# A change to a kernel

A Trainium2 kernel in raw Bass. Each change is traced through the code before it is run; then its result is given, and at the end why.

## The inputs

From the reference program:

~~~python
D_MODEL = 1024
BATCH = 1
SEQ = 128
DEPTH = 2
DEC_BATCH = 1
DEC_SEQ = 256
PAST_LEN = 128
GRID_W = 64
N_EVEN = (DEPTH + 1) // 2
N_ODD = DEPTH // 2
H_RET = 4
RET_DK = 128
RET_DV = 128
RET_W = H_RET * RET_DV
RET_CHUNK = 128
H_DIFF = 4
DIFF_QK = 64
DIFF_V = 128
DIFF_W = H_DIFF * DIFF_V
Q_BLOCK = 128
ROPE_BASE = 10000.0
HY_BANDS = 16
HY_EMB = 1 + 2 * HY_BANDS
HY_FH = 64
HY_DECAY_TARGET = 1e-2
HY_FAST = 0.3
HY_SLOW = 1.5
HY_SHIFT = 0.05
N_EXPERTS = 16
N_GROUPS = 4
TOP_K = 2
D_FF_EXPERT = 512
ALPHA = (2 * DEPTH) ** 0.25
BETA = (8 * DEPTH) ** -0.25
LN_EPS = 1e-5
kernel_name = 'hybrid_retention_diffattn_hyena_moe_diffusion_step'
~~~

The reference program's inputs, by name, type and shape:

~~~text
x_prompt: float32 [1, 128, 1024]
x_sample: float32 [1, 256, 1024]
cache_diff_k: float32 [1, 1, 128, 4, 128]
cache_diff_v: float32 [1, 1, 128, 4, 128]
state_ret_fwd: float32 [1, 1, 4, 128, 128]
state_ret_bwd: float32 [1, 1, 4, 128, 128]
c: float32 [1, 1024]
c_ctx: float32 [1024]
ada_w: float32 [2, 1024, 6144]
ada_b: float32 [2, 6144]
ln_w: float32 [2, 2, 1024]
ln_b: float32 [2, 2, 1024]
ev_w_in: float32 [1, 1024, 3584]
ev_w_out: float32 [1, 1024, 1024]
ret_decay_fwd: float32 [1, 4]
ret_decay_bwd: float32 [1, 4]
ret_gn_w: float32 [1, 512]
diff_lambda: float32 [1, 4, 64]
diff_subln_w: float32 [1, 128]
hy_w_in: float32 [1, 1024, 3072]
hy_conv_w: float32 [1, 3, 3072]
hy_conv_b: float32 [1, 3072]
hy_ffn_w1: float32 [1, 33, 64]
hy_ffn_b1: float32 [1, 64]
hy_ffn_w2: float32 [1, 64, 64]
hy_ffn_b2: float32 [1, 64]
hy_ffn_w3: float32 [1, 64, 2048]
hy_freq: float32 [1, 64]
hy_filter_bias: float32 [1, 1024]
hy_w_out: float32 [1, 1024, 1024]
router_w: float32 [1024, 16]
router_bias: float32 [16]
moe_w_gate: float32 [2, 16, 1024, 512]
moe_w_up: float32 [2, 16, 1024, 512]
moe_w_down: float32 [2, 16, 512, 1024]
~~~

## The kernel

This version passes the check below. Parts that the changes do not touch are left out, as marked.

~~~python
import math
from contextlib import ExitStack
import concourse.bass as bass
from concourse import mybir
import numpy as np
F32 = mybir.dt.float32
I32 = mybir.dt.int32
ACT = mybir.ActivationFunctionType
ALU = mybir.AluOpType
AX = mybir.AxisListType.X
P = 128
D = 1024
KT = D // P
NT = 3
T = NT * P
# ... lines 16 to 18 left out
NE = 16
# ... lines 20 to 27 left out
ALPHA = 4 ** 0.25
EPS = 1e-5
LAM_INIT = 0.8 - 0.6 * math.exp(0.0)
QK_SCALE = 64 ** -0.5
# ... lines 32 to 39 left out
ADA_ORDER = [(0, 0), (0, 1), (0, 3), (0, 2), (0, 4), (0, 5), (1, 0), (1, 1), (1, 2), (1, 3), (1, 4), (1, 5)]
# ... lines 41 to 54 left out
def ring_slots():
# ... lines 56 to 58 left out
    held, full, before = [None] * MOE_RING, [], []
    for n, slot in enumerate(slots):
        seen[slot] += 1
        full.append(16 * seen[slot])
        before.append(held[slot])
# ... lines 64 to 71 stand in the diff
    0, 128, 256, 384, 512, 640, 768, 1024, 1280, 1408)
M_N = 1536
# ... lines 74 to 85 left out
def constants():
    i = np.arange(P)
    keep = np.zeros((P, K_N))
# ... lines 89 to 91 left out
    keep[:, K_KEYG:K_KEYG + NG] = NG - np.arange(NG)
    keep[:, K_KEYE:K_KEYE + NE] = NE - np.arange(NE)
    n_ctx, n_smp = 2 * CTX - 1, 2 * (T - CTX) - 1
    keep[:, K_WF] = np.where(i == 0, 1, 2) / n_ctx
    keep[:, K_WF + 1] = np.where(i == 0, 1, 2) / n_smp
    keep[:, K_WF + 2] = 2 / n_smp
# ... lines 98 to 103 stand in the diff
    scale = P ** -0.5
    mix[:, M_RELF:M_RELF + P] = np.maximum(rel, 0)
    mix[:, M_RELB:M_RELB + P] = np.maximum(-rel, 0)
    mix[:, M_MF:M_MF + P] = (rel >= 0) * scale
    mix[:, M_MB:M_MB + P] = (rel <= 0) * scale
# ... lines 109 to 141 left out
def trunk_program(nc, a, out):
    ctx = ExitStack()
    with ctx:
        def sb(name, shape, dt=F32):
            return ctx.enter_context(nc.sbuf_tensor(name, shape, dt))
        def sem(name):
            return ctx.enter_context(nc.semaphore(name))
        ring = sb("ring", [P, RING, CHUNK])
        x = sb("x", [P, NT, D])
# ... lines 151 to 157 stand in the diff
        order = sb("order", [1, NE], I32)
        ada_bias = sb("ada_bias", [P, 512])
        bank = [ctx.enter_context(nc.psum_tensor(f"bank{i}", [P, 512], F32))[:, :] for i in range(8)]
        slots = nc.dram_tensor("slot_rows", [(MAX_BLOCKS + 4) * BLK, D], F32).ap()
        gates = nc.dram_tensor("gate_rows", [2, 2, 2, D], F32).ap()
        def at(off, *dims, rows=P, src=arena):
            n = math.prod(dims)
            v = src[0:rows, off:off + n]
            if len(dims) == 2:
                return v.rearrange("p (a b) -> p a b", b=dims[1])
            if len(dims) == 3:
                return v.rearrange("p (a b c) -> p a b c", b=dims[1], c=dims[2])
            return v
        top = [0]
        def tiny(*dims, rows=P):
            off = top[0]
            top[0] += math.prod(dims)
            return at(off, *dims, rows=rows, src=small)
        ident = keep[:, K_ID:K_ID + P]
        tri = keep[:, K_TRI:K_TRI + P]
# ... lines 178 to 184 stand in the diff
        gn_w = tiny(512)
        lam_in = tiny(4, 64)
        subln = tiny(P)
        decay = tiny(2 * H)
        lg = tiny(2 * H)
# ... lines 190 to 193 left out
        stats = tiny(NT, 12)
        mv = tiny(NT, 2)
        sd = tiny(NT)
        rstd = tiny(NT)
# ... lines 198 to 204 left out
        QR, KR, VR, GR, QD, KD, VD = range(EV_CHUNKS)
# ... lines 206 to 216 left out
        zeros = at(18432, D, rows=BLK)
        decay_bwd = s1[:, 0]
        qrT = at(0, H, T, src=hf)
        krT = at(1536, H, T, src=hf)
        rope_tmp = at(0, 512, src=xf)
# ... lines 222 to 230 stand in the diff
        silu_g = at(3840, FT, BLK)
        act_rows = at(3968, FT, BLK)
# ... lines 233 to 236 left out
        picked = at(8192, NT, 2, D)
        x0T = at(0, KT, T)
# ... lines 239 to 245 left out
        vT = at(15360, 2, T)
        dft = at(17408, DFT_N)
        feat = at(18688, T, rows=EMB)
        arg = at(16384, T, rows=FH)
        turns = at(16768, T, rows=FH)
# ... lines 251 to 258 stand in the diff
        score, sel, selm, eq, oh0, oh1, mask, soff = [rt(k, NT, NE) for k in range(8)]
        hi2, lo2 = rt(8, NT * NG, 2), rt(9, NT * NG, 2)
        m1, m2, gs, pen = [at(R0 + 480 + 12 * k, NT * NG) for k in range(4)]
        rmx = at(R0 + 528, NT)
        nblk, base, blk, weight, rank, places = [at(R0 + 540 + 16 * k, n) for k, n in enumerate((NE, NE, NE, NE, SORTED, NE))]
# ... lines 264 to 268 left out
        wsel = tiny(3, NT)
        mx = tiny(12, 2)
        nmx = tiny(12, 2)
        ssum = tiny(12, 2)
        rsum = tiny(12, 2)
        hstat = tiny(H, 6)
        hmv = tiny(NT, H, 2)
        hsd_ = tiny(NT, H)
# ... lines 277 to 283 stand in the diff
        mixc_in, ck_in = sem("mixc_in"), sem("ck_in")
        act_chain, dve_chain = sem("act_chain"), sem("dve_chain")
        cond_act, condT_mm, condT_rdy = sem("cond_act"), sem("condT_mm"), sem("condT_ready")
        ada_mm, mod_row, modT_mm, modT_rdy = sem("ada_mm"), sem("mod_row"), sem("modT_mm"), sem("modT_ready")
        gate_out = [sem(f"gate_out{n}") for n in range(4)]
        xT_mm, hT_act, hT_dve = sem("xT_mm"), sem("hT_act"), sem("hT_dve")
        lg_rdy, tab_act, tab_dve = sem("lg_ready"), sem("tab_act"), sem("tab_dve")
        proj_mm, proj_act, proj_dve = sem("proj_mm"), sem("proj_act"), sem("proj_dve")
        qkT_mm, qkT_act, qkT_dve = sem("qkT_mm"), sem("qkT_act"), sem("qkT_dve")
        rsc_mm, rsc_dve, kz_dve, kv_mm, kv_act, kv_dve = [sem(n) for n in (
            "rsc_mm", "rsc_dve", "kz_dve", "kv_mm", "kv_act", "kv_dve")]
        ret_mm, ret_var, ret_sd, ret_dve = [sem(n) for n in ("ret_mm", "ret_var", "ret_sd", "ret_dve")]
        dsc_mm, dmax, dexp, dcomb, daT_mm, daT, dpv_mm = [sem(n) for n in (
            "dsc_mm", "dmax", "dexp", "dcomb", "daT_mm", "daT", "dpv_mm")]
        att_ss, att_sd, att_dve = sem("att_ss"), sem("att_sd"), sem("att_dve")
        cT_mm, cT_act, cT_dve = sem("cT_mm"), sem("cT_act"), sem("cT_dve")
        mix_mm = [sem("mix_mm0"), sem("mix_mm1")]
# ... lines 301 to 306 stand in the diff
        MS = [{n: sem(f"{n}_{layer}") for n in (
            "row_in0", "row_in1", "row_rdy", "rowT_mm", "rowT", "gu_mm", "silu", "gated", "act", "down_mm", "evac_dve", "evac_act",
            "stored0", "stored1")} for layer in range(2)]
        fmm, farg, fsin = sem("filter_mm"), sem("filter_arg"), sem("filter_sin")
        hyc_mm, hyc = sem("hycols_mm"), sem("hycols")
        hy_mm, hy_act, hy_dve = sem("hy_mm"), sem("hy_act"), sem("hy_dve")
        taps_in = [sem("taps_in0"), sem("taps_in1")]
        dft_in = sem("dft_in")
        tap_mm, tap_dve, sp_mm, sp_act, ut_mm, ut_act, us_mm, us_dve, inv_mm, inv_dve = [sem(n) for n in (
            "tap_mm", "tap_dve", "spec_mm", "spec_act", "ut_mm", "ut_act", "us_mm", "us_dve", "inv_mm", "inv_dve")]
        lnrow_in = sem("lnrow_in")
        gathered = [sem(f"gathered{t}") for t in range(NT)]
        out_done = sem("out_done")
        idle_set = sem("idle_set")
        router_in = sem("router_in")
        first_in = sem("first_in")
        x_out = sem("x_out")
        OUT_DMAS = 4
# ... lines 325 to 328 left out
        def chunk_at(*what):
            return BEFORE.index(what) if what in BEFORE else HYBRID1 + BETWEEN.index(what)
# ... lines 331 to 333 left out
        def used(n):
            name, layer, c = chunk_of(n)
            if name == "ada":
                return ada_mm, ADA_ORDER.index((layer, c // 2)) + 1
            if name == "ev_in":
# ... lines 339 to 345 stand in the diff
            s = SLOT[n]
            return ring[:, s, :] if s < RING else at(SPARE + (s - RING) * CHUNK, CHUNK)
        def slot8(n):
            return slot_of(n).rearrange("p (k n) -> p k n", k=KT)
# ... lines 350 to 355 left out
        def expert_matrix(sp, layer, e, s, j):
            src = a[("moe_w_gate", "moe_w_up", "moe_w_down")[j]][layer].rearrange("e d f -> (e d) f")
            rows = D if j < 2 else 512
            src = src[bass.ds(e * rows, rows), :].rearrange("(p k) n -> p k n", p=P)
            dst = slot8(s + j) if j < 2 else slot4(s + j)
            sp.dma_start(dst, src).then_inc(ring_full[SLOT[s + j]], 16)
# ... lines 362 to 365 left out
            return reg
        def wait_counted(eng, semaphore, reg, step):
# ... lines 368 to 387 stand in the diff
            pool.wait_ge(mod_row, ADA_ORDER.index((l, q)) + 1)
            for j in range(4):
                pool.dma_start(gates[l, n % 2, :, j * HALF:j * HALF + HALF],
                               mod_rows[q][j * 32:j * 32 + 2, :]).then_inc(gate_out[n], 16)
        def pool_moe(pool, l):
# ... lines 393 to 422 left out
            pool.tensor_tensor(idle, wsel[:, 0, 0:1], wsel[:, 0, 0:1], ALU.add).then_inc(idle_set, 1)
# ... lines 424 to 432 left out
            for t in range(NT):
                for r in range(2):
                    pool.indirect_dma_start(picked[:, t, r, :], None, slots[:, :],
                                            bass.IndirectOffsetOnAxis(ap=idx[:, r * NT + t:r * NT + t + 1], axis=0)).then_inc(gathered[t], 16)
        def hy_half_loads(pool, half):
            for k in range(2):
                pool.dma_start(w3[half][:, k, :], a["hy_ffn_w3"][0][:, k * D + half * 512:k * D + half * 512 + 512]).then_inc(taps_in[half], 16)
# ... lines 440 to 445 left out
        def act_ada(act, l, q, b):
            act.wait_ge(ada_mm, ADA_ORDER.index((l, q)) + 1)
            act.activation(mod_rows[q], b[:, 0:HALF], ACT.Copy).then_inc(mod_row, 1)
        def pe_condition(pe):
            pe.wait_ge(cond_act, 1)
            pe.transpose(bank[7][:, 0:16], cond_rows, ident[0:16, 0:16]).then_inc(condT_mm, 1)
# ... lines 452 to 465 left out
        def pe_ada_columns(pe, l, q, b):
            pe.wait_ge(mod_row, ADA_ORDER.index((l, q)) + 1)
# ... lines 468 to 470 left out
        def dve_ada_columns(dve, l, q, b):
            dve.wait_ge(modT_mm, COLUMN_PAIRS.index((l, q)) + 1)
            src = b[:, 0:2 * P].rearrange("p (j o s) -> p o j s", j=2, o=4)[:, :, :, 0:2]
            dst = modT[:, 8 * q:8 * q + 8, :].rearrange("p (o j) g -> p o j g", o=4)
            if q in (0, 3):
                dve.tensor_copy(dst, src).then_inc(modT_rdy, 1)
            else:
                dve.tensor_scalar(dst, src, 1.0, None, ALU.add).then_inc(modT_rdy, 1)
# ... lines 479 to 488 stand in the diff
            pe.wait_ge(hT_act, 4)
            pe.wait_ge(hT_dve, 4)
            for c in range(EV_CHUNKS):
                n = chunk_at("ev_in", 0, c)
# ... lines 493 to 506 left out
        def pe_mixer(pe):
# ... lines 508 to 562 left out
            def to_keys(u):
                t = u // H
                pe.wait_ge(dcomb, u + 1)
                if u >= 1:
                    pe.wait_ge(daT, u)
# ... lines 568 to 570 left out
            def values(u):
                t, h = divmod(u, H)
                pe.wait_ge(daT, u + 1)
# ... lines 574 to 577 left out
                last.then_inc(dpv_mm, 1)
# ... lines 579 to 581 left out
            pe.wait_ge(mod_row, ADA_ORDER.index((0, 2)) + 1)
            for u in range(12):
# ... lines 584 to 586 left out
                if u == 1:
                    pe.wait_ge(ret_dve, 3)
# ... lines 589 to 594 left out
            for k in range(KT):
                if k == 3:
                    pe.wait_ge(mod_row, ADA_ORDER.index((0, 5)) + 1)
                for t in range(NT):
                    src = proj[:, t, QR if k < 4 else QD, (k % 4) * P:(k % 4 + 1) * P]
                    last = pe.transpose(bank[k][:, t * P:(t + 1) * P], src, ident)
                last.then_inc(cT_mm, 1)
# ... lines 602 to 626 stand in the diff
                for j in range(4):
                    last = pe.transpose(bank[u][:, j * P:(j + 1) * P], hT[:, 4 * half + j, t * P:(t + 1) * P], ident)
# ... lines 629 to 686 left out
            stores = pe.value_load(trips[0:1, 1:2], min_val=NE // 2, max_val=MAX_BLOCKS // 2)
            pe.wait_ge(S["rowT"], stores * 2 + 1)
# ... lines 689 to 696 stand in the diff
                if c >= 3:
                    pe.wait_ge(hy_dve, c - 2)
                if c == 2:
                    pe.wait_ge(dft_in, 16 * 4)
                    pe.matmul(bank[7][0:FH, 0:T], w1, feat, start=True, stop=True).then_inc(fmm, 1)
                if c == 5:
                    pe.wait_ge(fsin, 1)
                    pe.matmul(bank[7][0:FH, 0:T], w2, sinT, start=True, stop=True).then_inc(fmm, 1)
# ... lines 705 to 732 left out
            for half in range(2):
# ... lines 734 to 756 left out
                if half == 0:
                    input_to_tokens(1)
                    taps(NT)
                    pe.wait_ge(modT_rdy, 8)
                pe.wait_ge(us_dve, NT * (half + 1))
                for j in range(4):
# ... lines 763 to 769 left out
                    for i in range(4):
                        comp, m = divmod(i, 2)
                        o = 256 + (comp * 2 + m) * 256
# ... lines 773 to 779 stand in the diff
            return 2 * (m % 2)
# ... lines 781 to 783 left out
        def pe_dft(pe, o, src, m, comp):
# ... lines 785 to 787 left out
            for t in range(2):
                off = 256 + (comp * 2 + t) * 256 + (m - 1) * P
# ... lines 790 to 795 left out
        def chain(eng, s, count):
            def link(ins):
                count[0] += 1
                ins.then_inc(s, 1)
                eng.wait_ge(s, count[0])
# ... lines 801 to 804 left out
        def hy_dst(c):
            return x0T[:, c, :] if c < 8 else ufT[:, c - 8, :] if c < 16 else vT[:, c % 2, :]
        def mod_cols(m):
            sh = 24 * (m % 2)
            return (lambda k, g: modT[:, sh + 8 + k, g:g + 1]), (lambda k, g: modT[:, sh + k, g:g + 1])
        def act_modulate(act, m):
# ... lines 811 to 817 stand in the diff
        def dve_modulate(dve, m):
# ... lines 819 to 896 stand in the diff
            act.activation(score.rearrange("p t e -> p (t e)"), bank[7][:, 0:NT * NE], ACT.Sigmoid).then_inc(rscore, 1)
            for u in range(6):
                act.wait_ge(htok_mm, 6 * l + u + 1)
                act.activation(h_tok[:, u // 2, :].rearrange("p (k j s) -> p j s k", k=KT, j=KT)[:, u % 2 * 4:u % 2 * 4 + 4],
                               bank[u].rearrange("p (j s k) -> p j s k", j=4, k=KT), ACT.Copy).then_inc(htok_act, 1)
# ... lines 902 to 906 left out
            with act.Fori(0, pairs) as pair:
                for odd in range(2):
# ... lines 909 to 912 left out
                    act.activation(slot_out[odd][:, HALF:2 * HALF], bank[5][2 * BLK:4 * BLK, 0:HALF], ACT.Copy).then_inc(S["evac_act"], 1)
# ... lines 914 to 919 left out
        def dve_moe(dve, link, l):
            S = MS[l]
            dve.wait_ge(rscore, l + 1)
            dve.wait_ge(router_in, 32)
# ... lines 924 to 1025 left out
        def _(sp):
            for dst, src in ((cond_rows[0:8, :], a["c_ctx"].rearrange("(k p) -> k p", p=P)),
                             (cond_rows[8:16, :], a["c"][0].rearrange("(k p) -> k p", p=P)), (keep[:, :], a["c_keep"])):
                sp.dma_start(dst, src).then_inc(first_in, 16)
            sp.wait_ge(bias_zero, 1)
            sp.dma_start(ada_bias[0:24, :], a["ada_b"].rearrange("l (c n) -> (l c) n", n=512)).then_inc(first_in, 16)
            def load(n):
# ... lines 1033 to 1035 left out
                elif before is not None:
                    sp.wait_ge(*used(before))
                sp.dma_start(slot8(n), chunk_src(n)).then_inc(ring_full[SLOT[n]], 16)
            def expert_through(layer, e, j):
                ends = sp.value_load(table[0:1, bass.ds(e + 1, 1)], min_val=1, max_val=MAX_BLOCKS)
                if j < 2:
                    sp.wait_ge(MS[layer]["gu_mm"], ends)
                else:
                    sp.wait_ge(MS[layer]["down_mm"], ends)
            def load_moe(layer, first):
                for e in (0, 2, 1):
                    if e == 2 and layer == 0:
                        sp.wait_ge(cT_mm, KT)
# ... lines 1049 to 1054 stand in the diff
                            sp.wait_ge(modT_mm, 4 * (layer + 1))
                            sp.wait_ge(gate_out[2 * layer], 64)
                            sp.wait_ge(gate_out[2 * layer + 1], 64)
                        elif SLOT[n] < STAGING:
                            sp.wait_ge(*used(PREVIOUS[n]))
                        expert_matrix(sp, layer, e, first + 3 * e, j)
                sp.wait_ge(table_rdy, layer + 1)
                sp.wait_ge(order_rdy, layer + 1)
# ... lines 1063 to 1074 left out
            load_moe(0, MOE0)
            for n in range(HYBRID1, MOE1):
# ... lines 1077 to 1090 stand in the diff
            pool.dma_start(cv, a["cache_diff_v"][0, 0]).then_inc(mix_in, 16)
            pool.wait_ge(hyc_mm, 1)
# ... lines 1093 to 1095 left out
            for b in range(0, MAX_BLOCKS + 4, ZERO_STEP):
                pool.dma_start(rows[:, b:b + ZERO_STEP, :],
                               zeros.rearrange("p (o n) -> p o n", o=1).to_broadcast([BLK, ZERO_STEP, D])).then_inc(zeroed, 16)
            pool.wait_ge(xT_mm, KT)
            pool.dma_start(ck_raw, a["cache_diff_k"][0, 0].rearrange("t h d -> t (h d)")).then_inc(ck_in, 16)
            pool.wait_ge(proj_act, act_proj_count(KD))
            pool.dma_start(out[2][0, 0].rearrange("t h d -> t (h d)"), proj[:, 0, KD, :]).then_inc(out_done, 16)
            pool.wait_ge(proj_act, act_proj_count(VD))
            pool.dma_start(out[3][0, 0].rearrange("t h d -> t (h d)"), proj[:, 0, VD, :]).then_inc(out_done, 16)
# ... lines 1105 to 1123 stand in the diff
            pool.dma_start(w1, a["hy_ffn_w1"][0]).then_inc(dft_in, 16)
            pool.dma_start(w2, a["hy_ffn_w2"][0]).then_inc(dft_in, 16)
            hy_half_loads(pool, 0)
            pool.wait_ge(hy_mm, HY_T)
# ... lines 1128 to 1136 stand in the diff
        def tensor_program(pe):
            pe.wait_ge(first_in, 16 * 4)
# ... lines 1139 to 1144 left out
            pe.transpose(bank[7][:, 128:232], hy_rows, ident[0:104, 0:104]).then_inc(hyc_mm, 1)
            pe.wait_ge(x_in, 32)
# ... lines 1147 to 1154 stand in the diff
            pe_ada_columns(pe, 1, 0, bank[0])
            pe_ada(pe, 1, 2, bank[2])
            pe_ada_columns(pe, 1, 1, bank[1])
            pe_ada(pe, 1, 3, bank[7])
# ... lines 1159 to 1166 stand in the diff
            link = chain(act, act_chain, [0])
            one_dma = [
                (decay[:, 0:H], a["ret_decay_fwd"].to_broadcast([P, H])),
                (decay[:, H:2 * H], a["ret_decay_bwd"].to_broadcast([P, H])),
                (lam_in.rearrange("p a b -> p (a b)"), a["diff_lambda"].rearrange("o a b -> o (a b)").to_broadcast([P, 256])),
# ... lines 1172 to 1178 left out
            for dst, src in one_dma:
                act.dma_start(dst, src).then_inc(const_in, 16)
# ... lines 1181 to 1189 left out
            act.activation(lgt[:, 0, :], decay, ACT.Exp, scale=math.log(2.0)).then_inc(tab_act, 1)
# ... lines 1191 to 1202 left out
            act.activation(g_chunk, lg, ACT.Exp, scale=float(P)).then_inc(tab_act, 1)
            for c in range(EV_CHUNKS):
                for t in range(1 if c in ROPED else NT):
                    act.wait_ge(proj_mm, NT * c + t + 1)
                    act.activation(proj[:, t, c, :], bank[3 * (c % 2) + t], ACT.Silu if c == GR else ACT.Copy).then_inc(proj_act, 1)
                if c == 2:
                    act_ada(act, 0, 3, bank[6])
            for u in range(0, 17, 2):
                act.wait_ge(qkT_mm, u + 1)
                if u < 16:
                    act.activation(QKT[u // 4][1][:, u % 4, :], bank[u % 8][:, 0:T], ACT.Copy).then_inc(qkT_act, 1)
                else:
                    act.activation(ckT.rearrange("p h t -> p (h t)"), bank[0], ACT.Copy).then_inc(qkT_act, 1)
            for s in range(2):
                act.wait_ge(kv_mm, s + 1)
                act.wait_ge(zeroed, 16 * ZERO_DMAS)
                act.activation(s_out[:, s].rearrange("p h e -> p (h e)"), bank[3 + s], ACT.Copy).then_inc(kv_act, 1)
            for t in range(NT):
                act.wait_ge(ret_var, t + 1)
                act.activation(hsd_[:, t, :], hmv[:, t, :, 1], ACT.Sqrt, bias=eps_col, scale=1.0).then_inc(ret_sd, 1)
            def exps(u):
# ... lines 1224 to 1228 left out
                for r in range(2):
                    last = act.activation(probs[:, u % 2, r, 0:n], bank[2 * (u % 2) + r][:, 0:n], ACT.Exp,
                                          bias=nmx[:, u, r:r + 1], scale=QK_SCALE, accum_out=ssum[:, u, r:r + 1])
                last.then_inc(dexp, 1)
            act.wait_ge(ret_mm, 3)
# ... lines 1234 to 1236 left out
            for u in range(12):
                act.wait_ge(daT_mm, u + 1)
                if u >= 2:
                    act.wait_ge(dpv_mm, u - 1)
                n = P if u < H else 3 * P
                act.activation(adT[:, u % 2, 0:n], bank[4][:, 0:n], ACT.Copy).then_inc(daT, 1)
                if u < 10:
                    exps(u + 2)
            for t in range(NT):
                act.wait_ge(att_ss, t + 1)
                act.activation(hsd_[:, t, :], hmv[:, t, :, 0], ACT.Sqrt, bias=eps_col, scale=1.0 / P).then_inc(att_sd, 1)
            act_ada(act, 0, 4, bank[4])
            act_ada(act, 0, 5, bank[3])
# ... lines 1250 to 1257 stand in the diff
            for c in range(HY_T):
                if c == 2:
# ... lines 1260 to 1267 left out
                act.activation(hy_dst(c), bank[c % 3][:, 0:T], ACT.Identity, bias=hy_cols[:, 72 + c:73 + c],
                               scale=hy_cols[:, 24 + c:25 + c]).then_inc(hy_act, 1)
            for half in range(2):
                for t in range(NT):
                    act.wait_ge(ut_mm, NT * half + t + 1)
                    act.activation(u_tok[:, t, :], bank[4 + t], ACT.Copy).then_inc(ut_act, 1)
                act_ada(act, 1, 4 + half, bank[6 if half else 7])
                for m in range(NT):
# ... lines 1276 to 1283 stand in the diff
        def vector_program(dve):
# ... lines 1285 to 1290 stand in the diff
                            bank[7][:, 0:16].rearrange("p (g k) -> p g k", g=2)).then_inc(condT_rdy, 1)
            dve_ada_columns(dve, 0, 0, bank[0])
# ... lines 1293 to 1309 left out
            dve.wait_ge(xT_mm, KT)
# ... lines 1311 to 1314 left out
            dve.tensor_tensor(lg, lgt[:, 3, :], is0, ALU.subtract).then_inc(lg_rdy, 1)
# ... lines 1316 to 1322 left out
            for c in ROPED:
# ... lines 1324 to 1327 left out
                for t in (1, 2):
                    dve.wait_ge(proj_mm, NT * c + t + 1)
                    src, dst = bank[3 * (c % 2) + t], proj[:, t, c, :]
# ... lines 1331 to 1403 left out
            dve.wait_ge(ret_dve, 3)
            for t in range(NT):
                dve.wait_ge(dpv_mm, H * (t + 1))
# ... lines 1407 to 1414 left out
            for t in range(NT):
                dve.wait_ge(att_sd, t + 1)
                link(dve.reciprocal(hrs[:, t, :], hsd_[:, t, :]))
                for h in range(H):
                    hs = slice(h * P, (h + 1) * P)
                    last = dve.scalar_tensor_tensor(proj[:, t, QD, hs], bank[5 + t][:, hs], hrs[:, t, h:h + 1], subln, ALU.mult, ALU.mult)
                last.then_inc(att_dve, 1)
            for k in range(1, KT, 2):
# ... lines 1423 to 1430 stand in the diff
                dve_ada_columns(dve, 1, q, bank[b])
            dve_modulate(dve, 2)
# ... lines 1433 to 1459 left out
            def window_taps(u):
# ... lines 1461 to 1471 left out
                dve.tensor_tensor(b, tmp, b, ALU.subtract).then_inc(tap_dve, 1)
# ... lines 1473 to 1475 left out
            for half in range(2):
# ... lines 1477 to 1479 left out
                for m in range(NT):
# ... lines 1481 to 1483 left out
                    hr, hs = spec[:, 0, m, :], spec[:, 1, m, :]
# ... lines 1485 to 1491 left out
                    dve.tensor_tensor(hs, prod[:, 2, :], prod[:, 3, :], ALU.add).then_inc(us_dve, 1)
# ... lines 1493 to 1495 left out
                for j in range(4):
                    k = 4 * half + j
                    dve.wait_ge(inv_mm, k + 1)
# ... lines 1499 to 1506 stand in the diff
        'ada_w', 'ada_b', 'ln_w', 'ln_b', 'ev_w_in', 'ev_w_out', 'ret_decay_fwd', 'ret_decay_bwd', 'ret_gn_w',
        'diff_lambda', 'diff_subln_w', 'hy_w_in', 'hy_conv_w', 'hy_conv_b', 'hy_ffn_w1', 'hy_ffn_b1', 'hy_ffn_w2',
        'hy_ffn_b2', 'hy_ffn_w3', 'hy_freq', 'hy_filter_bias', 'hy_w_out', 'router_w', 'router_bias',
# ... lines 1510 to 1524 left out
~~~

## The check

Each version is built for the chip and then run in the instruction-level simulator with its race detector on. The run must end, and the outputs must be finite and agree with the reference within bounds. A version can fail by a data race, a semaphore race, a deadlock, NaN or inf, wrong values, a read of memory that it has not written, or a refusal by the build. The simulator fills memory that was never written with NaN and refuses most reads of bytes that still belong to an earlier tile.

## Change 1, to the kernel above

~~~diff
--- before.py
+++ after.py
@@ -64,8 +64,8 @@
         held[slot] = n
     return slots, full, before
 SLOT, FULL, PREVIOUS = ring_slots()
-K_ID, K_TRI, K_ONE, K_KEYG, K_KEYE, K_WF, K_LEFT, K_J, K_RANK, K_BEFORE = 0, 128, 256, 384, 388, 404, 407, 408, 409, 422
-K_N = 678
+K_ID, K_TRI, K_ONE, K_KEYG, K_KEYE, K_WF, K_LEFT, K_J, K_RANK, K_BEFORE, K_FOLD = 0, 128, 256, 384, 388, 404, 407, 408, 409, 422, 678
+K_N = 694
 FIRST = 3
 SORTED = NE - FIRST
 M_RELF, M_RELB, M_MF, M_MB, M_XI, M_XB, M_RC, M_RS, M_DC, M_DS = (
@@ -98,6 +98,7 @@
     keep[:, K_LEFT] = P - 1 - i
     keep[:, K_J] = i
     keep[:, K_RANK:K_RANK + SORTED] = position_ranks()
+    keep[:, K_FOLD:K_FOLD + NE] = (i[:, None] % 32 == np.arange(NE)[None, :])
     keep[:, K_BEFORE:K_BEFORE + NE * NE] = np.tril(np.ones((NE, NE)), -1).reshape(-1)
     mix = np.zeros((P, M_N))
     rel = i[None, :] - i[:, None]
@@ -151,7 +152,7 @@
         hT = sb("hT", [P, KT, T])
         arena = sb("arena", [P, 19456])
         keep = sb("keep", [P, K_N])
-        small = sb("small", [P, 1664])
+        small = sb("small", [P, 1760])
         idx = sb("idx", [P, 2 * NT], I32)
         table = sb("table", [1, NE + 1], I32)
         trips = sb("trips", [1, 2], I32)
@@ -178,7 +179,7 @@
         ones = keep[:, K_ONE:K_ONE + P]
         xf = x[:, :, :].rearrange("p t d -> p (t d)")
         hf = hT[:, :, :].rearrange("p k t -> p (k t)")
-        router_w = tiny(KT, NE)
+        router_w = tiny(KT, 32)
         router_b = tiny(NE)
         condT = tiny(KT * 2 + 32)
         modT = tiny(48, 2)
@@ -222,9 +223,9 @@
         qxi = at(0, 4, H, P, src=xf)
         kz23 = at(2048, 2, 512, src=xf)
         ck_raw = at(2560, 512, src=xf)
-        probs = at(0, 2, 2, 384, src=xf)
-        adiff = at(1536, 2, 384, src=xf)
-        adT = at(2304, 2, 384, src=xf)
+        probs = at(7680, 2, 2, 384)
+        adiff = at(14848, 2, 384)
+        adT = at(15616, 2, 384)
         h_tok = at(0, NT, D)
         slot_in = at(3072, 512, rows=2 * BLK)
         slot_inT = at(3584, KT, BLK)
@@ -251,8 +252,12 @@
         sinT = at(19072, T, rows=FH)
         w1 = at(9216, FH, rows=EMB)
         w2 = at(9344, FH, rows=FH)
-        xf_rows = hf.rearrange("p (t d) -> p t d", t=NT)
-        LN_AT = [(0, at(4096, NT, D)), (14336, None), (3072, xf_rows), (14336, None)]
+        LN_ROWS = 14336
+        TILE_ROWS = [((512, 1024), (1536, 4096), (2560, 4608), (5120, 6144)),
+                     ((3072, 3584), (4096, 4608), (5120, 5632), (6144, 6656))]
+        ROWS_DUE = [128, 192, 320, 384]
+        logit_parts = at(2048, T)
+        X_BANKS = [(6, 7), (0, 1), (2, 3)]
         R0 = 4736
         def rt(k, *dims):
             return at(R0 + 48 * k, *dims)
@@ -277,7 +282,8 @@
         hrs = tiny(NT, H)
         eps_col = tiny(1)
         idle = tiny(1)
-        assert top[0] <= 1664
+        warm = tiny(1)
+        assert top[0] <= 1760
         ring_full = [sem(f"ring_full{s}") for s in range(MOE_RING)]
         const_in, x_in, mix_in, hy_in_s = [sem(n) for n in ("const_in", "x_in", "mix_in", "hy_in")]
         bias_zero = sem("bias_zero")
@@ -301,6 +307,8 @@
         ln_in, ln_var, ln_sd, ln_rstd, ln_nrm, ln_w, x_rdy = [sem(n) for n in (
             "ln_in", "ln_var", "ln_sd", "ln_rstd", "ln_nrm", "ln_w", "x_ready")]
         x_again = sem("x_again")
+        tile_var, tile_sd, x_half, xT_half = [sem(n) for n in ("tile_var", "tile_sd", "x_half", "xT_half")]
+        tile_act, tile_dve, parts_mm, parts_act = [sem(n) for n in ("tile_act", "tile_dve", "parts_mm", "parts_act")]
         rlog_mm, rscore, htok_mm, htok_act = [sem(n) for n in ("rlog_mm", "rscore", "htok_mm", "htok_act")]
         mask_rdy, pos_mm, table_rdy, idx_rdy, zero_rdy, trips_rdy, order_rdy, zeroed, scattered, ln_first = [sem(n) for n in (
             "mask_ready", "pos_mm", "table_ready", "idx_ready", "zero_ready", "trips_ready", "order_ready", "zeroed", "scattered", "rows_scaled")]
@@ -339,7 +347,7 @@
                 return proj_mm, NT * (c + 1)
             if name == "hy_in":
                 return hy_mm, 4 * (c + 1)
-            return mix_mm[0 if name == "ev_out" else 1], NT * (c + 1)
+            return mix_mm[0 if name == "ev_out" else 1], 2 * NT - 1 + c
         def full(n):
             return ring_full[SLOT[n]], FULL[n]
         def slot_of(n):
@@ -368,20 +376,26 @@
             eng.wait_ge(semaphore, reg)
             eng.reg_add(reg, reg, step)
         def ln_rows(pool, n):
-            off = LN_AT[n][0]
             l, s = n // 2, n % 2
-            g = at(off, 2, D)
+            g = at(LN_ROWS, 2, D)
             pool.wait_ge(gate_out[n], 64)
             for group in range(2):
                 pool.dma_start(g[:, group, :], gates[l, s, group:group + 1, :].to_broadcast([P, D])).then_inc(lnrow_in, 16)
-            pool.dma_start(at(off + 2 * D, D), a["ln_w"][l, s:s + 1, :].to_broadcast([P, D])).then_inc(lnrow_in, 16)
-            pool.dma_start(at(off + 3 * D, D), a["ln_b"][l, s:s + 1, :].to_broadcast([P, D])).then_inc(lnrow_in, 16)
+            pool.dma_start(at(LN_ROWS + 2 * D, D), a["ln_w"][l, s:s + 1, :].to_broadcast([P, D])).then_inc(lnrow_in, 16)
+            pool.dma_start(at(LN_ROWS + 3 * D, D), a["ln_b"][l, s:s + 1, :].to_broadcast([P, D])).then_inc(lnrow_in, 16)
+        def tile_row(n, kind, half):
+            return at(TILE_ROWS[n // 2][kind][half], 512)
+        def tile_rows(pool, n):
+            l = n // 2
+            pool.wait_ge(gate_out[n], 64)
+            for kind, src in enumerate((gates[l, 0, 0:1, :], gates[l, 0, 1:2, :], a["ln_w"][l, 0:1, :], a["ln_b"][l, 0:1, :])):
+                for half in range(2):
+                    pool.dma_start(tile_row(n, kind, half), src[:, half * 512:half * 512 + 512].to_broadcast([P, 512])).then_inc(lnrow_in, 16)
         def ln_sum(n, t):
-            r = LN_AT[n][1]
-            return picked[:, t, 0, :] if r is None else r[:, t, :]
+            return picked[:, t, 0, :]
         def pool_ln(pool, n):
-            b = at(LN_AT[n][0] + 3 * D, D)
-            pool.wait_ge(ln_w, n + 1)
+            b = at(LN_ROWS + 3 * D, D)
+            pool.wait_ge(ln_w, n // 2 + 1)
             pool.tensor_tensor(x[:, 0, :], ln_sum(n, 0), b, ALU.add).then_inc(x_rdy, 1)
         def pool_gates(pool, n):
             l, q = GATE_PAIRS[n]
@@ -479,10 +493,10 @@
         def pe_modulate(pe, m):
             for k in range(KT):
                 if k >= 4:
-                    pe.wait_ge(hT_dve if k % 2 else hT_act, 4 * m + (k - 4) // 2 + 1)
+                    pe.wait_ge(hT_dve if k % 2 else hT_act, 2 * m + (k - 4) // 2 + 1)
                 for t in range(NT):
                     if k == 0 and m > 0:
-                        pe.wait_ge(x_rdy, NT * (m - 1) + t + 1)
+                        pe.wait_ge(x_rdy, t + 1)
                     last = pe.transpose(bank[3 + k % 4][:, t * P:(t + 1) * P], x[:, t, k * P:(k + 1) * P], ident)
                 last.then_inc(xT_mm, 1)
         def pe_projections(pe):
@@ -602,25 +616,49 @@
             pe.wait_ge(cT_act, 4)
             pe.wait_ge(cT_dve, 4)
             pe_ada_columns(pe, 0, 4, bank[7])
-            pe_output(pe, chunk_at("ev_out", 0, 0), hT, mix_mm[0])
-        def pe_output(pe, n0, src, done):
-            for half in range(2):
+            pe_output(pe, 0, chunk_at("ev_out", 0, 0), hT)
+        def pe_output(pe, l, n0, src):
+            def output(t, half):
                 pe.wait_ge(*full(n0 + half))
-                for t in range(NT):
-                    for k in range(KT):
-                        last = pe.matmul(bank[2 * t + half], src[:, k, t * P:(t + 1) * P], slot8(n0 + half)[:, k, :],
-                                         start=k == 0, stop=k == KT - 1)
-                    last.then_inc(done, 1)
+                for k in range(KT):
+                    last = pe.matmul(bank[2 * t + half], src[:, k, t * P:(t + 1) * P], slot8(n0 + half)[:, k, :],
+                                     start=k == 0, stop=k == KT - 1)
+                last.then_inc(mix_mm[l], 1)
+            def to_channels(t):
+                for half in range(2):
+                    pe.wait_ge(x_half, 2 * NT * l + 2 * t + half + 1)
+                    for j in range(4):
+                        k = 4 * half + j
+                        last = pe.transpose(bank[X_BANKS[t][half]][:, j * P:(j + 1) * P], x[:, t, k * P:(k + 1) * P], ident)
+                    last.then_inc(xT_half, 1)
+            def route(t):
+                pe.wait_ge(tile_act, 2 * NT * l + 2 * t + 2)
+                if t == NT - 1:
+                    pe.wait_ge(tile_dve, l + 1)
+                for k in range(KT):
+                    q = k % 4
+                    last = pe.matmul(bank[6][32 * q:32 * q + 32, t * P:(t + 1) * P], router_w[:, k, :], hT[:, k, t * P:(t + 1) * P],
+                                     start=k < 4, stop=k >= 4)
+                last.then_inc(parts_mm, 1)
+            output(0, 0)
+            output(0, 1)
+            output(1, 0)
+            output(1, 1)
+            output(2, 0)
+            to_channels(0)
+            output(2, 1)
+            pe.wait_ge(router_in, 32)
+            to_channels(1)
+            route(0)
+            route(1)
+            to_channels(2)
+            route(2)
         def pe_moe(pe, l, first):
             S = MS[l]
-            m = 2 * l + 1
-            pe.wait_ge(hT_act, 4 * (m + 1))
-            pe.wait_ge(hT_dve, 4 * (m + 1))
-            pe.wait_ge(router_in, 32)
+            pe.wait_ge(parts_act, l + 1)
             for t in range(NT):
-                for k in range(KT):
-                    last = pe.matmul(bank[7][:, t * NE:(t + 1) * NE], hT[:, k, t * P:(t + 1) * P], router_w[:, k, :],
-                                     start=k == 0, stop=k == KT - 1)
+                last = pe.matmul(bank[7][:, t * NE:(t + 1) * NE], logit_parts[:, t * P:(t + 1) * P], keep[:, K_FOLD:K_FOLD + NE],
+                                 start=True, stop=True)
             last.then_inc(rlog_mm, 1)
             for u in range(6):
                 t, half = divmod(u, 2)
@@ -689,8 +727,8 @@
             pe.wait_ge(S["evac_dve"], stores * 2 + 1)
             pe.wait_ge(S["evac_act"], stores * 2 + 1)
         def pe_hyena(pe):
-            pe.wait_ge(hT_act, 4 * 3)
-            pe.wait_ge(hT_dve, 4 * 3)
+            pe.wait_ge(hT_act, 4 * 2)
+            pe.wait_ge(hT_dve, 4 * 2)
             for c in range(HY_T):
                 n = chunk_at("hy_in", 0, c // 4)
                 pe.wait_ge(*full(n))
@@ -773,7 +811,8 @@
                         last = pe.matmul(b[:, P:T], spec[:, comp, 1 + m, js], dft[:, o:o + 256], start=i == 0, stop=i == 3)
                     last.then_inc(inv_mm, 1)
             pe.wait_ge(inv_dve, KT)
-            pe_output(pe, chunk_at("hy_out", 0, 0), x0T, mix_mm[1])
+            pe.wait_ge(mod_row, ADA_ORDER.index((1, 5)) + 1)
+            pe_output(pe, 1, chunk_at("hy_out", 0, 0), x0T)
         def tap_bank(u):
             return 2 * (u % 2)
         def us_bank(m):
@@ -811,7 +850,7 @@
             scale, shift = mod_cols(m)
             act.wait_ge(modT_rdy, 2 * (m + 1))
             for k in range(0, KT, 2):
-                act.wait_ge(xT_mm, KT * m + k + 1)
+                act.wait_ge(xT_mm, KT * (m // 2) + k + 1)
                 for g, ts in enumerate((slice(0, P), slice(P, T))):
                     last = act.activation(hT[:, k, ts], bank[3 + k % 4][:, ts], ACT.Identity, bias=shift(k, g), scale=scale(k, g))
                 last.then_inc(hT_act, 1)
@@ -819,78 +858,119 @@
             scale, shift = mod_cols(m)
             dve.wait_ge(modT_rdy, 2 * (m + 1))
             for k in range(1, KT, 2):
-                dve.wait_ge(xT_mm, KT * m + k + 1)
+                dve.wait_ge(xT_mm, KT * (m // 2) + k + 1)
                 for g, ts in enumerate((slice(0, P), slice(P, T))):
                     last = dve.tensor_scalar(hT[:, k, ts], bank[3 + k % 4][:, ts], scale(k, g), shift(k, g), ALU.mult, ALU.add)
                 last.then_inc(hT_dve, 1)
         def act_ln(act, n):
+            j = n // 2
             if n == 1:
                 act_ada(act, 1, 0, bank[0])
-            if n % 2:
-                for t in range(NT):
-                    if n == 1 and t == 2:
-                        act_ada(act, 1, 1, bank[1])
-                    act.wait_ge(gathered[t], 32 * (n // 2 + 1))
-                    act.activation(ln_sum(n, t), ln_sum(n, t), ACT.Copy, scale=wsel[:, 0, t:t + 1]).then_inc(ln_first, 1)
             for t in range(NT):
-                act.wait_ge(ln_var, NT * n + t + 1)
+                if n == 1 and t == 2:
+                    act_ada(act, 1, 1, bank[1])
+                act.wait_ge(gathered[t], 32 * (j + 1))
+                act.activation(ln_sum(n, t), ln_sum(n, t), ACT.Copy, scale=wsel[:, 0, t:t + 1]).then_inc(ln_first, 1)
+            for t in range(NT):
+                act.wait_ge(ln_var, NT * j + t + 1)
                 act.activation(sd[:, t:t + 1], mv[:, t, 1:2], ACT.Sqrt, bias=eps_col, scale=1.0).then_inc(ln_sd, 1)
                 if t == 0:
-                    act.wait_ge(ln_rstd, n + 1)
+                    act.wait_ge(ln_rstd, j + 1)
                     act.activation(ln_sum(n, 0), ln_sum(n, 0), ACT.Identity, bias=nmr[:, 0:1], scale=rstd[:, 0:1]).then_inc(ln_nrm, 1)
                     if n == 1:
                         act_ada(act, 1, 2, bank[2])
             if n == 1:
                 act_ada(act, 1, 3, bank[7])
+        def act_tiles(act, n):
+            l, m = n // 2, n + 1
+            scale, shift = mod_cols(m)
+            def root(t):
+                act.wait_ge(tile_var, NT * l + t + 1)
+                act.activation(sd[:, t:t + 1], mv[:, t, 1:2], ACT.Sqrt, bias=eps_col, scale=1.0).then_inc(tile_sd, 1)
+            def channels(t, half, count=4):
+                g = 0 if t == 0 else 1
+                act.wait_ge(xT_half, 2 * NT * l + 2 * t + half + 1)
+                for j in range(count):
+                    k = 4 * half + j
+                    last = act.activation(hT[:, k, t * P:(t + 1) * P], bank[X_BANKS[t][half]][:, j * P:(j + 1) * P], ACT.Identity,
+                                          bias=shift(k, g), scale=scale(k, g))
+                last.then_inc(tile_act, 1)
+            act.wait_ge(modT_rdy, 2 * (m + 1))
+            root(0)
+            root(1)
+            channels(0, 0)
+            channels(0, 1)
+            channels(1, 0)
+            root(2)
+            channels(1, 1)
+            act.activation(warm, eps_col, ACT.Sigmoid)
+            channels(2, 0)
+            channels(2, 1, count=2)
+            act.wait_ge(parts_mm, NT * (l + 1))
+            act.activation(logit_parts, bank[6][:, 0:T], ACT.Copy).then_inc(parts_act, 1)
         def dve_ln(dve, link, n):
-            off = LN_AT[n][0]
-            g, w, b = at(off, 2, D), at(off + 2 * D, D), at(off + 3 * D, D)
-            def gated_half(t, half):
-                hs = slice(half * 512, half * 512 + 512)
-                return dve.tensor_tensor(ln_sum(n, t)[:, hs], bank[2 * t + half], g[:, 0 if t == 0 else 1, hs], ALU.mult)
+            c = n // 2
+            g, w, b = at(LN_ROWS, 2, D), at(LN_ROWS + 2 * D, D), at(LN_ROWS + 3 * D, D)
             def total(t):
                 r = ln_sum(n, t)
                 gt = g[:, 0 if t == 0 else 1, :]
-                if n % 2 == 0:
-                    dve.wait_ge(mix_mm[n // 2], NT + t + 1)
-                    gated_half(t, 1).then_inc(ln_in, 1)
-                else:
-                    dve.wait_ge(gathered[t], 32 * (n // 2 + 1))
-                    dve.wait_ge(ln_first, NT * (n // 2) + t + 1)
-                    link(dve.scalar_tensor_tensor(r, picked[:, t, 1, :], wsel[:, 1, t:t + 1], r, ALU.mult, ALU.add))
-                    dve.tensor_tensor(r, r, gt, ALU.mult).then_inc(ln_in, 1)
-                dve.wait_ge(ln_in, NT * n + t + 1)
+                dve.wait_ge(gathered[t], 32 * (c + 1))
+                dve.wait_ge(ln_first, NT * c + t + 1)
+                link(dve.scalar_tensor_tensor(r, picked[:, t, 1, :], wsel[:, 1, t:t + 1], r, ALU.mult, ALU.add))
+                link(dve.tensor_tensor(r, r, gt, ALU.mult))
                 link(dve.scalar_tensor_tensor(r, x[:, t, :], ALPHA, r, ALU.mult, ALU.add))
                 dve.bn_stats(stats[:, t, 0:6], r[:, 0:512])
                 link(dve.bn_stats(stats[:, t, 6:12], r[:, 512:1024]))
                 dve.bn_aggr(mv[:, t, :], stats[:, t, :]).then_inc(ln_var, 1)
-            dve.wait_ge(lnrow_in, 64 * (n + 1))
-            if n % 2 == 0:
-                for t in range(NT):
-                    dve.wait_ge(mix_mm[n // 2], t + 1)
-                    gated_half(t, 0)
-            if n == 0:
-                dve.wait_ge(x_again, 32)
+            dve.wait_ge(lnrow_in, ROWS_DUE[n])
             total(0)
             total(1)
-            dve.wait_ge(ln_sd, NT * n + 1)
+            dve.wait_ge(ln_sd, NT * c + 1)
             link(dve.reciprocal(rstd[:, 0:1], sd[:, 0:1]))
             dve.tensor_scalar(nmr[:, 0:1], mv[:, 0, 0:1], rstd[:, 0:1], -1.0, ALU.mult, ALU.mult).then_inc(ln_rstd, 1)
             def centre(t):
-                dve.wait_ge(ln_var, NT * n + t + 1)
+                dve.wait_ge(ln_var, NT * c + t + 1)
                 link(dve.scalar_tensor_tensor(ln_sum(n, t), ln_sum(n, t), mv[:, t, 0:1], w, ALU.subtract, ALU.mult))
             def rescale(t):
-                dve.wait_ge(ln_sd, NT * n + t + 1)
+                dve.wait_ge(ln_sd, NT * c + t + 1)
                 link(dve.reciprocal(rstd[:, t:t + 1], sd[:, t:t + 1]))
-                dve.wait_ge(x_rdy, NT * n + t)
+                dve.wait_ge(x_rdy, NT * c + t)
                 dve.scalar_tensor_tensor(x[:, t, :], ln_sum(n, t), rstd[:, t:t + 1], b, ALU.mult, ALU.add).then_inc(x_rdy, 1)
             centre(1)
-            dve.wait_ge(ln_nrm, n + 1)
+            dve.wait_ge(ln_nrm, c + 1)
             dve.tensor_tensor(ln_sum(n, 0), ln_sum(n, 0), w, ALU.mult).then_inc(ln_w, 1)
             total(2)
             rescale(1)
             centre(2)
             rescale(2)
+        def dve_tiles(dve, link, n):
+            l, m = n // 2, n + 1
+            scale, shift = mod_cols(m)
+            dve.wait_ge(lnrow_in, ROWS_DUE[n])
+            if n == 0:
+                dve.wait_ge(x_again, 32)
+            for t in range(NT):
+                halves = [x[:, t, 512 * half:512 * half + 512] for half in range(2)]
+                for half, xh in enumerate(halves):
+                    dve.wait_ge(mix_mm[l], 2 * t + half + 1)
+                    y = bank[2 * t + half]
+                    link(dve.tensor_tensor(y, y, tile_row(n, 0 if t == 0 else 1, half), ALU.mult))
+                    link(dve.scalar_tensor_tensor(xh, xh, ALPHA, y, ALU.mult, ALU.add))
+                    last = dve.bn_stats(stats[:, t, 6 * half:6 * half + 6], xh)
+                link(last)
+                dve.bn_aggr(mv[:, t, :], stats[:, t, :]).then_inc(tile_var, 1)
+                dve.wait_ge(tile_sd, NT * l + t + 1)
+                link(dve.reciprocal(rstd[:, t:t + 1], sd[:, t:t + 1]))
+                for half, xh in enumerate(halves):
+                    link(dve.scalar_tensor_tensor(xh, xh, mv[:, t, 0:1], tile_row(n, 2, half), ALU.subtract, ALU.mult))
+                    dve.scalar_tensor_tensor(xh, xh, rstd[:, t:t + 1], tile_row(n, 3, half), ALU.mult, ALU.add).then_inc(x_half, 1)
+            t = NT - 1
+            dve.wait_ge(modT_rdy, 2 * (m + 1))
+            dve.wait_ge(xT_half, 2 * NT * (l + 1))
+            for k in (6, 7):
+                last = dve.tensor_scalar(hT[:, k, t * P:(t + 1) * P], bank[X_BANKS[t][1]][:, (k - 4) * P:(k - 3) * P],
+                                         scale(k, 1), shift(k, 1), ALU.mult, ALU.add)
+            last.then_inc(tile_dve, 1)
         def act_moe(act, l):
             S = MS[l]
             act.wait_ge(rlog_mm, l + 1)
@@ -1049,6 +1129,7 @@
                         sp.wait_ge(out_done, 16 * OUT_DMAS)
                     if e == 2 and layer == 1:
                         sp.wait_ge(inv_dve, KT)
+                        sp.wait_ge(lnrow_in, ROWS_DUE[2])
                     for j in range(3):
                         n = first + 3 * e + j
                         if SLOT[n] == STAGING:
@@ -1077,14 +1158,14 @@
                 load(n)
             load_moe(1, MOE1)
             for t in range(NT):
-                sp.wait_ge(x_rdy, 3 * NT + t + 1)
+                sp.wait_ge(x_rdy, NT + t + 1)
                 sp.dma_start(out[0][0] if t == 0 else out[1][0, (t - 1) * P:t * P, :], x[:, t, :]).then_inc(x_out, 16)
             sp.wait_ge(x_out, 16 * NT)
             sp.wait_ge(out_done, 16 * OUT_DMAS)
         @block.gpsimd
         def gpsimd_program(pool):
             pool.dma_start(mixc, a["c_mix"]).then_inc(mixc_in, 16)
-            pool.dma_start(router_w, a["router_w"].rearrange("(k p) e -> p k e", p=P)).then_inc(router_in, 16)
+            pool.dma_start(router_w[:, :, 0:NE], a["router_w"].rearrange("(k p) e -> p k e", p=P)).then_inc(router_in, 16)
             pool.dma_start(router_b, a["router_bias"].rearrange("(o e) -> o e", o=1).to_broadcast([P, NE])).then_inc(router_in, 16)
             pool.dma_start(s0[:, 0], a["state_ret_fwd"][0, 0].rearrange("h d e -> d h e")).then_inc(mix_in, 16)
             pool.dma_start(s0[:, 1], a["state_ret_bwd"][0, 0].rearrange("h d e -> d h e")).then_inc(mix_in, 16)
@@ -1105,19 +1186,18 @@
             pool.wait_ge(kv_act, 2)
             for k in range(2):
                 pool.dma_start(out[4 + k][0, 0].rearrange("h d e -> d h e"), s_out[:, k]).then_inc(out_done, 16)
-            pool_gates(pool, 0)
-            pool.wait_ge(daT, 12)
-            pool.wait_ge(dpv_mm, 12)
+            pool.wait_ge(ret_mm, NT)
             pool.dma_start(x[:, 0, :], a["x_prompt"][0]).then_inc(x_again, 16)
             pool.dma_start(x[:, 1:3, :], a["x_sample"][0].rearrange("(t p) d -> p t d", p=P)).then_inc(x_again, 16)
+            pool_gates(pool, 0)
+            pool.wait_ge(ret_dve, NT)
+            pool.wait_ge(out_done, 16 * OUT_DMAS)
+            tile_rows(pool, 0)
             pool_gates(pool, 1)
-            pool.wait_ge(cT_mm, KT)
-            pool.wait_ge(out_done, 16 * 4)
-            ln_rows(pool, 0)
-            pool_ln(pool, 0)
+            pool.wait_ge(x_half, 2 * NT)
             pool_moe(pool, 0)
             pool_ln(pool, 1)
-            pool.wait_ge(x_rdy, 2 * NT)
+            pool.wait_ge(x_rdy, NT)
             pool.dma_start(dft, a["c_dft"]).then_inc(dft_in, 16)
             pool.dma_start(feat, a["c_feat"]).then_inc(dft_in, 16)
             pool_gates(pool, 2)
@@ -1128,9 +1208,8 @@
             hy_half_loads(pool, 1)
             pool_gates(pool, 3)
             pool.wait_ge(inv_dve, KT)
-            ln_rows(pool, 2)
-            pool_ln(pool, 2)
-            pool.wait_ge(x_rdy, 9)
+            tile_rows(pool, 2)
+            pool.wait_ge(x_half, 4 * NT)
             pool_moe(pool, 1)
             pool_ln(pool, 3)
         @block.tensor
@@ -1147,8 +1226,6 @@
             pe_modulate(pe, 0)
             pe_projections(pe)
             pe_mixer(pe)
-            pe.wait_ge(ln_in, NT)
-            pe_modulate(pe, 1)
             pe_moe(pe, 0, MOE0)
             pe_ada(pe, 1, 0, bank[0])
             pe_ada(pe, 1, 1, bank[1])
@@ -1159,8 +1236,6 @@
             pe_ada_columns(pe, 1, 3, bank[7])
             pe_modulate(pe, 2)
             pe_hyena(pe)
-            pe.wait_ge(ln_in, 3 * NT)
-            pe_modulate(pe, 3)
             pe_moe(pe, 1, MOE1)
         @block.scalar
         def scalar_program(act):
@@ -1250,8 +1325,7 @@
             for k in range(0, KT, 2):
                 act.wait_ge(cT_mm, k + 1)
                 act.activation(hT[:, k, :], bank[k][:, 0:T], ACT.Copy).then_inc(cT_act, 1)
-            act_ln(act, 0)
-            act_modulate(act, 1)
+            act_tiles(act, 0)
             act_moe(act, 0)
             act_ln(act, 1)
             act_modulate(act, 2)
@@ -1276,8 +1350,7 @@
                     for comp in range(2):
                         act.wait_ge(sp_mm, 2 * (NT * half + m) + comp + 1)
                         act.activation(spec[:, comp, m, :], bank[2 + comp], ACT.Copy, scale=keep[:, K_WF + m:K_WF + m + 1]).then_inc(sp_act, 1)
-            act_ln(act, 2)
-            act_modulate(act, 3)
+            act_tiles(act, 2)
             act_moe(act, 1)
             act_ln(act, 3)
         @block.vector
@@ -1285,6 +1358,7 @@
             link = chain(dve, dve_chain, [0])
             dve.memset(ada_bias[:, :], 0.0).then_inc(bias_zero, 1)
             dve.memset(eps_col, EPS)
+            dve.memset(router_w[:, :, NE:32], 0.0)
             dve.memset(condT[:, 2 * KT:], 0.0)
             dve.wait_ge(condT_mm, 1)
             dve.tensor_copy(condT[:, 0:2 * KT].rearrange("p (k g) -> p g k", g=2),
@@ -1423,8 +1497,7 @@
                 dve.wait_ge(cT_mm, k + 1)
                 dve.tensor_copy(hT[:, k, :], bank[k][:, 0:T]).then_inc(cT_dve, 1)
             dve_ada_columns(dve, 0, 4, bank[7])
-            dve_ln(dve, link, 0)
-            dve_modulate(dve, 1)
+            dve_tiles(dve, link, 0)
             dve_moe(dve, link, 0)
             dve_ln(dve, link, 1)
             for q, b in ((0, 0), (1, 1), (3, 7)):
@@ -1499,8 +1572,7 @@
                     link(dve.scalar_tensor_tensor(ufT[:, k, :], ufT[:, k, :], hy_cols[:, 96 + k:97 + k], bank[inv_bank(k)][:, 0:T],
                                                   ALU.mult, ALU.add))
                     dve.tensor_tensor(x0T[:, k, :], x0T[:, k, :], ufT[:, k, :], ALU.mult).then_inc(inv_dve, 1)
-            dve_ln(dve, link, 2)
-            dve_modulate(dve, 3)
+            dve_tiles(dve, link, 2)
             dve_moe(dve, link, 1)
             dve_ln(dve, link, 3)
 _INS = ['x_prompt', 'x_sample', 'cache_diff_k', 'cache_diff_v', 'state_ret_fwd', 'state_ret_bwd', 'c', 'c_ctx',
~~~

### Trace

**Step 1. Hunks in order.**
- Constants: `K_FOLD` (678..694) is added to `keep`. `small` grows to 1760, `router_w` becomes `tiny(KT, 32)`, and `warm` is new.
- `probs`, `adiff`, `adT` move from `xf` to arena 7680, 14848, 15616.
- `LN_AT` goes. `LN_ROWS`, `TILE_ROWS`, `ROWS_DUE`, `logit_parts` (2048..2432), `X_BANKS` come.
- New semaphores: `tile_var`, `tile_sd`, `x_half`, `xT_half`, `tile_act`, `tile_dve`, `parts_mm`, `parts_act`.
- `used`, the row loaders and `pool_ln` are recounted.
- `pe_modulate`, `pe_output`, `pe_moe` and `pe_hyena` are recounted or rewritten: logits accumulate in bank 6, then are folded into bank 7.
- `act_ln` and `dve_ln` serve only n = 1, 3. `act_tiles` and `dve_tiles` serve n = 0, 2.
- The `x` reload moves up to `ret_mm`, and waits on `daT`, `dpv_mm` and `cT_mm` leave the pool queue. The sync queue gains a `lnrow_in` wait.

**Step 2. Recounted semaphores.** Does every old count still match?
- `hT_act` gets 4 from modulate 0 and 4 from modulate 2. With m = 2, `2 * m + (k - 4) // 2 + 1` gives 5 and 6, and `pe_hyena` waits for 8.
- `xT_mm` for m = 2 starts at 8 = `KT * (m // 2)`.
- `x_rdy` gives 3 per remaining norm; m = 2 waits for 1..3, and the output stores wait for `NT + t + 1` = 4..6.
- `lnrow_in` gets 8 DMAs = 128, then 64 (192), 128 (320), 64 (384), which equals `ROWS_DUE`. The call of `ln_rows` for n = 1, 3 is in left-out lines.
- `mix_mm`: outputs run (0,0),(0,1),(1,0),(1,1),(2,0),(2,1). Chunk 0 is last read at 5 and chunk 1 at 6; `2 * NT - 1 + c` gives 5 and 6.

**Step 3. Can the three engines block each other?** PE finishes five outputs without DVE. DVE tile 0 meets `mix_mm` 2, then `tile_var` 1; ACT `root(0)` answers; `x_half` reaches 2. DVE tile 1 needs counts 3 and 4, already issued, and `root(1)` answers. `to_channels(0)` gives `xT_half` 2, after which `output(2, 1)` gives `mix_mm` 6. ACT `channels(1, 0)` needs `xT_half` 3, which needs `x_half` 3, available. `root(2)` then releases DVE tile 2. `route(1)` waits for `tile_act` 4, which `channels(1, 1)` supplies. `to_channels(2)` waits for `x_half` 5 and 6, and `route(2)` for `tile_act` 6 and `tile_dve` 1. No cycle; layer 1 adds 6, 6 and 1 to those bases.

**Step 4. Bank reuse by PE.** `X_BANKS[1]` is (0, 1), the output banks of tile 0. The first transpose waits for `x_half` 3, after DVE finished tile 0. `X_BANKS[2]` is (2, 3), waiting for `x_half` 5, after tile 1. Bank 6 holds tile 0's transposes, and `route(0)` waits for `tile_act` 2, after ACT read banks 6 and 7. Bank 7's earlier DVE reader, `dve_ada_columns(dve, 0, 4, bank[7])`, precedes `x_half` in DVE order. Bank 6 as a transpose target is covered by `cT_act` 4.

**Step 5. Router accumulation.** For k = 0..3, `start` is true in quadrants 0, 1, 2, 3; k = 4..7 accumulate in the same quadrants. The Trainium skill's PSUM page says `first_mm` clears bits per bank and quadrant, not data. Tile t+1's start therefore clears bits after tile t's group has closed, and its columns are disjoint. The fold with `i % 32 == n` sums the four quadrants. Columns 16..31 of `router_w` are zeroed by `dve.memset(router_w[:, :, NE:32], 0.0)` before `condT_rdy`. The values are right.

**Step 6. Space.** The tiny region grows by 128 + 1 = 129 against a limit raised by 96, so the old total must be at most 1631. Some `tiny` lines are left out, so the total cannot be formed; the printed ones sum to about 1427.

**Step 7. Arena bytes.** Rows for n = 0 lie at 512..2048, 2560..3072, 4096..5632 and 6144..6656. A base of 0 for `proj` fits these gaps (its definition is left out): KR, VR, GR and KD of tiles 0 and 1, with QR, QD and VD spared. KR, VR and GR are dead at `ret_dve` NT, KD at that point too, with `out_done` for the stored one. `probs` 7680..9216 would be KR, VR, GR of tile 2. ACT waits for `ret_mm` 3, which frees KR and VR. Does DVE still read GR when `exps(1)` writes 8832..8960? The order of `dmax` against the retention gating is in left-out lines, so this stays open.

`logit_parts` lies in `h_tok` and, in layer 1, in `x0T`. ACT writes it after `parts_mm`, behind all outputs, and writes `h_tok` only after `rlog_mm`. Ordered.

**Step 8. The early reload of `x`.** `qxi`, `kz23` and `ck_raw` are read by PE, up to `ret_mm` 3, and the three attention buffers have left `xf`. DVE waits for `x_again` 32 before tile arithmetic. Nothing printed still uses `xf`.

**Step 9. DVE chain.** `y` is multiplied in place in PSUM with one PSUM input and one SBUF row, fp32, a legal form. Each dependent pair passes through `link`; `bn_aggr` follows `link(last)`, and `mv` returns through `tile_sd`.

**Step 10. Who reads the last transpose bank?** For t = 2, half = 1, `X_BANKS[2][1]` is bank 3.
- ACT: `channels(2, 1, count=2)` waits for `xT_half` 6, then reads `bank[3]` columns 0..256, all 128 partitions.
- DVE: `dve.wait_ge(xT_half, 2 * NT * (l + 1))`, also 6, then reads `bank[X_BANKS[t][1]][:, (k - 4) * P:(k - 3) * P]` for k = 6, 7: `bank[3]` columns 256..512, all 128 partitions.

Does anything order the two? ACT signals `tile_act` and DVE signals `tile_dve`; only PE waits on either. `modT_rdy` is met long before. The same increment releases both, so nothing orders the two sets of reads. The PSUM page states that ScalarE and VectorE reads of one bank and quadrant collide, disjoint columns included, and return wrong data. The printed even/odd splits, `act_modulate`/`dve_modulate` and `cT`, give each engine its own bank. Layer 1 repeats the overlap.

**Step 11. Weighing.** The counts, the waits and the router arithmetic hold. One printed pair is unordered in one PSUM bank: bank 3, ACT against DVE, in both layers. The `probs`/GR overlap would also be a data race, but it rests on unseen lines. The doubt is whether the check counts two reads of disjoint columns as a bank conflict. The forecast is a bank conflict at the split of the third tile's last channels.

Verdict before the run: it fails with a data race (chance of passing: 42 in 100).

### Result

The version failed with a data race.

~~~text
PsumBankConflict: PSUM bank conflict (core 0): Activation READ(bank3) and the earlier DVE READ(bank3) both use PSUM bank 3, partitions 0-31, and nothing orders them: the earlier instruction is DVE instruction #295 and engine Activation is only synchronized with DVE instructions through #293.
Prior Instruction I-6794 : DVE TensorScalarPtr out=[dt.float32@hT_set+2944:[[3072, 128], [1, 128]]] in=[dt.float32@bank3_set+384:[[512, 128], [1, 128]], dt.float32@small_set+399:[[1760, 128], [1, 1]], dt.float32@small_set+383:[[1760, 128], [1, 1]]] op0=AluOpType.mult reverse0=False op1=AluOpType.add reverse1=False apply_transpose=False is_tensor_scalar_addr=False is_scalar_tensor_tensor=False is_tensor_tensor_scan=False negate_second_output=False  update:S[tile_dve]++1
Current Instruction I-5899 : ACT Activation wait:S[xT_half]>=6 out=[dt.float32@hT_set+1792:[[3072, 128], [1, 128]]] in=[dt.float32@bank3_set:[[512, 128], [1, 128]], dt.float32@small_set+377:[[1760, 128], [1, 1]], dt.float32@small_set+393:[[1760, 128], [1, 1]], 0] func=ActivationFunctionType.Identity 
~~~

## Trying a fix

Step 10 found this: I-5899 is ACT's k = 4 read, released by `xT_half` 6; I-6794 is DVE #295, k = 7, both in bank 3 of layer 0. A repair must separate the banks or order the readers; a second bank keeps the split concurrent.

~~~diff
--- before.py
+++ after.py
@@ -630,5 +630,6 @@
                     for j in range(4):
                         k = 4 * half + j
-                        last = pe.transpose(bank[X_BANKS[t][half]][:, j * P:(j + 1) * P], x[:, t, k * P:(k + 1) * P], ident)
+                        b = 5 if t == NT - 1 and k >= 6 else X_BANKS[t][half]
+                        last = pe.transpose(bank[b][:, j * P:(j + 1) * P], x[:, t, k * P:(k + 1) * P], ident)
                     last.then_inc(xT_half, 1)
             def route(t):
@@ -969,5 +970,5 @@
             dve.wait_ge(xT_half, 2 * NT * (l + 1))
             for k in (6, 7):
-                last = dve.tensor_scalar(hT[:, k, t * P:(t + 1) * P], bank[X_BANKS[t][1]][:, (k - 4) * P:(k - 3) * P],
+                last = dve.tensor_scalar(hT[:, k, t * P:(t + 1) * P], bank[5][:, (k - 4) * P:(k - 3) * P],
                                          scale(k, 1), shift(k, 1), ALU.mult, ALU.add)
             last.then_inc(tile_dve, 1)
~~~

ACT keeps bank 3 and DVE reads bank 5. Bank 5 held `output(2, 1)`; its last DVE read precedes `x_half` 6, which PE awaits before these transposes. `route(2)` awaits `tile_dve`, so the later writes of bank 5 in `pe_moe` follow the DVE reads. No count or space total changes. The remaining risk is a hidden second fault: the fold, layer 1's row placement and the recounted waits lie beyond the point where the first run stopped. Chance of passing: 77 in 100.

The patched version passed the check.

The run confirms that bank 5 cures the fault for both layers; the patched version was not run on a chip. ACT and DVE keep their split and nothing of the change is given up.

Two wordings need correction. "must separate the banks or order the readers": leaving all four channels to ACT would also remove the pair. "the recounted waits lie beyond": some had been passed, such as `mix_mm` and `ROWS_DUE[0]`.

## Why change 1 failed

The rule is the Trainium skill's page on PSUM: two different engines must not access one bank and quadrant at once, reads against reads and disjoint columns included. The check applies it as a missing order.

Before the change, parity protected these channels. `act_modulate` took even k and `dve_modulate` odd k from `bank[3 + k % 4]`, so ACT read banks 3 and 5, DVE banks 4 and 6.

A chip would be harmed when the reads overlap: the page measured `PSUM_COLLISION` and wrong data. That is not run for this kernel.

The trace in hindsight. The forecast was right, and step 10 decided it. Step 11's doubt, whether reads of disjoint columns count, is settled: they do. Step 6 could not form the total; the build got past `assert top[0] <= 1760`, so it fits. Step 7 guessed the base of `proj` and left `probs` over GR of tile 2 open. The patched version keeps `probs` at 7680 and passed, so the checker found no race there. Step 8 named the readers of `qxi`, `kz23` and `ck_raw` from left-out lines. It also passed over `rope_tmp`, whose printed definition `at(0, 512, src=xf)` lies in `xf` too; its uses are in left-out lines, and the patched version has the same early reload.

To carry over. When two of TensorE, ScalarE and VectorE can access PSUM at the same time, as when a change splits the evacuation of one PSUM tile between ScalarE and VectorE, check that their accesses lie in different banks or quadrants, or that semaphores order them. Disjoint columns and read-only access do not separate them.
